# A change to a kernel

A Trainium2 kernel in raw Bass. Each change is traced through the code before it is run; then its result is given, and at the end why.

## The inputs

From the reference program:

~~~python
D_MODEL = 1024
BATCH = 1
SEQ = 512
DEPTH = 1
DEC_BATCH = 8
DEC_SEQ = 4
PAST_LEN = 4096
PAGE_SIZE = 128
N_META = 16
EPS = 1e-6
GDN_HEADS = 8
GDN_DK = 64
GDN_DV = 64
CONV_W = 4
GDN_CHUNK = 64
MLA_HEADS = 8
MLA_D_NOPE = 64
MLA_D_ROPE = 32
MLA_D_V = 64
Q_LORA = 384
KV_LORA = 256
ROPE_THETA = 10000.0
Q_BLOCK = 128
D_FF = 4 * D_MODEL
GDN_QK_W = GDN_HEADS * GDN_DK
GDN_V_W = GDN_HEADS * GDN_DV
CONV_CH = 2 * GDN_QK_W + GDN_V_W
MLA_V_W = MLA_HEADS * MLA_D_V
MIX_WIDTH = GDN_V_W + MLA_V_W
IN_SIZES = (CONV_CH, GDN_V_W, GDN_HEADS, GDN_HEADS, Q_LORA, KV_LORA, MLA_D_ROPE)
IN_COLS = CONV_CH + GDN_V_W + 2 * GDN_HEADS + Q_LORA + KV_LORA + MLA_D_ROPE
MLA_SCALE = (MLA_D_NOPE + MLA_D_ROPE) ** -0.5
kernel_name = 'hymba_gdn_mla_step'
_drawn_inputs = setup_inputs
def setup_inputs(seed: int = 0) -> dict:
    key = jax.random.key(seed)
    ks = jax.random.split(key, 24)
    f32 = jnp.float32
    n_pages = PAST_LEN // PAGE_SIZE
    n_used = DEC_BATCH * n_pages
    n_pool = (5 * n_used) // 4
    def nrm(k, shape, scale):
        return jax.random.normal(k, shape, f32) * scale
    def gain(k, shape):
        return 1.0 + 0.1 * jax.random.normal(k, shape, f32)
    page_table = jax.random.permutation(ks[6], n_pool)[:n_used].reshape(DEC_BATCH, n_pages).astype(jnp.int32)
    dt = jnp.exp(jax.random.uniform(ks[10], (DEPTH, GDN_HEADS), f32, math.log(1e-3), math.log(1e-1)))
    dt_bias = dt + jnp.log(-jnp.expm1(-dt))
    a_log = jnp.log(jax.random.uniform(ks[9], (DEPTH, GDN_HEADS), f32, 1.0, 16.0))
    return {
        'x_prompt': nrm(ks[0], (BATCH, SEQ, D_MODEL), 1.0),
        'x_sample': nrm(ks[1], (DEC_BATCH, DEC_SEQ, D_MODEL), 1.0),
        'cache_latent': nrm(ks[2], (DEPTH, n_pool, PAGE_SIZE, KV_LORA), 1.0),
        'cache_krope': nrm(ks[3], (DEPTH, n_pool, PAGE_SIZE, MLA_D_ROPE), 1.0),
        'state_conv': nrm(ks[4], (DEPTH, DEC_BATCH, CONV_W - 1, CONV_CH), 1.0),
        'state_ssm': nrm(ks[5], (DEPTH, DEC_BATCH, GDN_HEADS, GDN_DK, GDN_DV), GDN_DK ** -0.5),
        'page_table': page_table,
        'meta_tokens': nrm(ks[7], (N_META, D_MODEL), 1.0),
        'norm_mix_g': gain(ks[8], (DEPTH, D_MODEL)),
        'w_in': nrm(ks[11], (DEPTH, D_MODEL, IN_COLS), D_MODEL ** -0.5),
        'conv_w': nrm(ks[12], (DEPTH, CONV_W, CONV_CH), CONV_W ** -0.5),
        'a_log': a_log,
        'dt_bias': dt_bias,
        'gdn_norm_g': gain(ks[13], (DEPTH, GDN_DV)),
        'q_norm_g': gain(ks[14], (DEPTH, Q_LORA)),
        'w_q_b': nrm(ks[15], (DEPTH, Q_LORA, MLA_HEADS, MLA_D_NOPE + MLA_D_ROPE), Q_LORA ** -0.5),
        'kv_norm_g': gain(ks[16], (DEPTH, KV_LORA)),
        'w_kv_b': nrm(ks[17], (DEPTH, KV_LORA, MLA_HEADS, MLA_D_NOPE + MLA_D_V), KV_LORA ** -0.5),
        'w_out': nrm(ks[18], (DEPTH, MIX_WIDTH, D_MODEL), MIX_WIDTH ** -0.5),
        'norm_mlp_g': gain(ks[19], (DEPTH, D_MODEL)),
        'w_up': nrm(ks[20], (DEPTH, D_MODEL, D_FF), D_MODEL ** -0.5),
        'w_down': nrm(ks[21], (DEPTH, D_FF, D_MODEL), D_FF ** -0.5),
        'final_norm_g': gain(ks[22], (D_MODEL,)),
    }
def setup_inputs(seed=0):
    import zlib
    import numpy as np
    out = dict(_drawn_inputs(seed))
    spreads = {}
    factors = {'cache_latent': 3.067, 'cache_krope': 5.683, 'q_norm_g': 5.974}
    for name, (base, spread) in spreads.items():
        noise = np.random.default_rng([zlib.crc32(name.encode()), seed]).standard_normal(out[name].shape)
        drawn = base * np.exp(spread * noise) if base else spread * noise
        out[name] = jnp.asarray(drawn.astype(out[name].dtype))
    for name, factor in factors.items():
        out[name] = (out[name] * factor).astype(out[name].dtype)
    return out
~~~

## The kernel

This version passes the check below. Parts that the changes do not touch are left out, as marked.

~~~python
from contextlib import ExitStack
import numpy as np
import concourse.bass as bass
from concourse import mybir
F32 = mybir.dt.float32
F32R = mybir.dt.float32r
I32 = mybir.dt.int32
ALU = mybir.AluOpType
ACT = mybir.ActivationFunctionType
AX_ = mybir.AxisListType.X
P = 128
DM = 1024
DT = DM // P
NP = 528
BS, TS = 8, 4
NS = BS * TS
T = NP + NS
META = 16
# ... lines 19 to 21 left out
H = 8
DK = 64
CH = 16
NU = T // CH
NUP = NP // CH
PAIRS = H // 2
EPS = 1e-6
DN, DR = 64, 32
KV = 256
# ... lines 31 to 33 left out
NPAGE = 32
SCALE = float(DN + DR) ** -0.5
WC = 256
# ... lines 37 to 39 left out
def shape_constants():
# ... lines 41 to 80 left out
    rows = {k: np.ascontiguousarray(v.reshape(H, -1), dtype=np.float32) for k, v in r.items()}
    return big, rows
def blob(parts):
    at, where = 0, {}
# ... lines 85 to 90 left out
VEC = {}
# ... lines 92 to 95 left out
def build(nc, big_at, row_at, a):
# ... lines 97 to 101 left out
    DVE_STEP = steps_in_order("norms_inverted a_abs gates beta_negated rl_diff decay_diff or_sum or_normed "
                              "ql_copied q_padded")
    limit = nc.sbuf_usable_end
    def put(name, shape, dt, at):
        size = int(np.prod(shape[1:])) * 4
        assert at + size <= limit, (name, at + size, limit)
        return nc.alloc_sbuf_tensor_at(name, shape, dt, offset=at), at + (size + 31 & ~31)
    at = nc.sbuf_base + 31 & ~31
    nbig = sum(n for _, n in big_at.values())
    nrow = sum(n for _, n in row_at.values())
    HT, at = put("HT", [P, DT, T], F32, at)
    x_at = at
    XH, at = put("XH", [P, DT, T], F32R, at)
    XL, at = put("XL", [P, DT, T], F32R, at)
# ... lines 116 to 122 left out
    WH[1], at = put("WH1", [P, DT, WC], F32R, at)
    WL[0], at = put("WL0", [P, DT, WC], F32R, at)
    WL[1], at = put("WL1", [P, DT, WC], F32R, at)
    CST, at = put("CST", [P, nbig], F32, at)
# ... lines 127 to 135 stand in the diff
    KQT, r1 = put("KQT", [P, 8, T], F32, r0)
    MIXT, _ = put("MIXT", [P, DT, T], F32, r0)
    XS = [put(f"XS{i}", [P, DM], F32, r0 + i * DM * 4)[0] for i in range(2)]
    GM, at = put("GM", [P, DM], F32, r0 + 2 * DM * 4)
    XR, _ = put("XR", [P, 2, 5], F32, at)
    VBD, r2 = put("VBD", [P, PAIRS, NU, 2, CH], F32, r1)
    XN, _ = put("XN", [P, 5, DM], F32, r2)
    ZG, r3 = put("ZG", [P, PAIRS, T], F32, r2)
    LATT, at = put("LATT", [P, 2, T], F32, r3)
    KROPE, at = put("KROPE", [P, T], F32, at)
    spec_at = at
    SPEC, at = put("SPEC", [P, T], F32, at)
    CQ, at = put("CQ", [P, 3, T], F32, at)
    TAIL, r4 = put("TAIL", [P, 12, 48], F32, at)
    XP, CV = [None, None], [None, None]
    XPW = 3 + NP + BS * 7
# ... lines 152 to 155 left out
    CSN, at = put("CSN", [BS * 3, 12 * P], F32, at)
    CST3, conv_end = put("CST3", [P, 12, BS * 3], F32, at)
    CONVO, _ = put("CONVO", [48, 12 * P], F32, raw_at)
    LNAT, _ = put("LNAT", [P, 5, KV + DR], F32, raw_at + DT * WC * 4)
    at = r4
    AX, ATX, P1, TI, KDX, VB = [], [], [], [], [], []
    for i in range(2):
        for name, held, shape in (("AX", AX, [P, 2, P]), ("ATX", ATX, [P, P]), ("P1_", P1, [P, P]),
                                  ("TI", TI, [P, P]), ("KDX", KDX, [P, P]), ("VB", VB, [P, DK])):
            t, at = put(f"{name}{i}", shape, F32, at)
            held.append(t)
    AB2, at = put("AB2", [P, 2, P], F32, at)
    AB4, at = put("AB4", [P, 2, P], F32, at)
    B8, at = put("B8", [P, P], F32, at)
    P2, at = put("P2", [P, P], F32, at)
    P4, at = put("P4", [P, P], F32, at)
    YB, at = put("YB", [P, DK], F32, at)
    VNX, at = put("VNX", [P, PAIRS, DK], F32, at)
    VNC, at = put("VNC", [P, DK], F32, at)
    OS, at = put("OS", [P, DK], F32, at)
    SD, at = put("SD", [P, PAIRS, DK], F32, at)
    ST, at = put("ST", [P, PAIRS, DK], F32, at)
    gdn_end = at
    ROWS, at = put("ROWS", [H, nrow], F32, r4)
    SCR, at = put("SCR", [H, T], F32, at)
    BROW, at = put("BROW", [H, 3, T], F32, at)
    assert at >= conv_end
    RNR, at = put("RNR", [H, 2, T], F32, at)
    RL, at = put("RL", [P, 7, NU], F32, at)
    EGL, at = put("EGL", [P, PAIRS, NU], F32, at)
    EGLS, at = put("EGLS", [P, PAIRS, BS], F32, at)
    KBD, _ = put("KBD", [P, PAIRS, NU, 2, CH], F32, x_at)
    QBD, _ = put("QBD", [P, PAIRS, NU, 2, CH], F32, x_at + DT * T * 4)
    GW, _ = put("GW", [P, 2, NU, CH], F32, tmp_at)
    SS, at = put("SS", [P, PAIRS, BS, DK], F32, w_at)
    OR, at = put("OR", [P, NU + 1, DK], F32, at)
    W1, at = put("W1", [P, 4, DK], F32, at)
    W2, at = put("W2", [P, 4, PAIRS, DK], F32, at)
    RED, at = put("RED", [P, DK], F32, at)
    AB1C, at = put("AB1C", [P, 3, NU, CH], F32, at)
    assert at <= w_at + 4 * DT * WC * 4
    ORQ, _ = put("ORQ", [P, NU, DK], F32, x_at + DT * T * 4)
    QT, _ = put("QT", [96, H, T], F32, x_at)
    KT, _ = put("KT", [96, H, T], F32, x_at + DT * T * 4)
    VN, at = put("VN", [P, 5, H * 64], F32, r1)
    QRT, at = put("QRT", [P, T], F32, at)
    PR, PT = [None, None], [None, None]
    PR[0], at = put("PR0", [P, NP], F32, at)
    PR[1], at = put("PR1", [P, NP], F32, at)
    assert at <= r2
    PT[0], at = put("PT0", [P, 5, P], F32, r2)
    PT[1], at = put("PT1", [P, 5, P], F32, at)
# ... lines 208 to 222 stand in the diff
    SME, at = put("SME", [P, 2, 4], F32, at)
    ML, at = put("ML", [P, 2, 4], F32, at)
    WVB, at = put("WVB", [P, 2, H * 64], F32, max(at, gdn_end))
# ... lines 226 to 246 stand in the diff
    AR = [None, None]
    AR[0], at = put("AR0", [P, T], F32, at)
    AR[1], at = put("AR1", [P, T], F32, at)
    YO, _ = put("YO", [P, 5, DM], F32, r1)
    GF, at = put("GF", [P, DM], F32, r0)
    YR, at = put("YR", [P, 2, 5], F32, at)
    YTILES = [(META + P * i, P) for i in range(4)] + [(NP, NS)]
    N_STORES = 5 * 2 + 2 + 1 + BS + 2 + PAIRS
# ... lines 255 to 258 left out
    with ctx:
        made = {}
        def sem(name):
            if name not in made:
                made[name] = ctx.enter_context(nc.semaphore(name))
            return made[name]
        def ps(name, shape, dt=F32):
            return ctx.enter_context(nc.psum_tensor(name, shape, dt))
        PS = ps("PS", [P, 8, 512])
# ... lines 268 to 270 left out
        def vecs(name, k=0, rows=P):
            o, _ = VEC[name]
            return VECS[0:rows, o + k:o + k + 1]
        class Chain:
            def __init__(self, eng, name):
                self.eng, self.sem, self.n = eng, sem(name), 0
            def __call__(self, ins):
                self.n += 1
                ins.then_inc(self.sem, 1)
                self.eng.wait_ge(self.sem, self.n)
# ... lines 281 to 294 stand in the diff
        headmask = cst("headmask")
        block = ctx.enter_context(nc.Block())
        @block.sync
        def _(sp):
            sp.dma_start(ident, a["big"][:, 0:P]).then_inc(sem("ident_in"), 16)
            for i in range(5):
                n = min(P, T - P * i)
                sp.dma_start(XN[0:n, i, :], a["hin"][P * i:P * i + n, :]).then_inc(sem(f"x_in{i}"), 16)
                if i == 0:
                    sp.dma_start(GM[:, :], a["gmix"]).then_inc(sem("gm_in"), 16)
            sp.dma_start(VECS[:, :], a["vec"]).then_inc(sem("vec_in"), 16)
            def load_weights(w):
                if w >= 2:
                    sp.wait_ge(sem("w_split"), w - 1)
                sp.dma_start(RAW[w % 2][:, :, :], a["w_stream"][w]).then_inc(sem(f"w_in{w % 2}"), 16)
            load_weights(0)
            sp.dma_start(CST[:, P:], a["big"][:, P:]).then_inc(sem("cst_in"), 16)
            sp.dma_start(CSN[:, :], a["cstate"]).then_inc(sem("cstate_in"), 16)
            for w in range(1, N_IN):
                load_weights(w)
                if w == 8:
                    sp.wait_ge(sem("silu_done"), 12)
                    sp.dma_start(ROWS[:, :], a["rows"]).then_inc(sem("rows_in"), 16)
            sp.wait_ge(sem("tile_done"), 22)
            sp.wait_ge(sem("lat_done"), 2)
            sp.dma_start(PG[:, :], a["pages"].broadcast_to([P, BS * NPAGE])).then_inc(sem("pages_in"), 16)
            sp.dma_start(SS[:, :, :, :], a["sstate"]).then_inc(sem("ss_in"), 16)
            out = [0]
            def store(dst, src):
                sp.dma_start(dst, src).then_inc(sem("stored"), 16)
                out[0] += 16
            sp.wait_ge(sem("lat_rows"), 5)
            for i in range(5):
                n = min(P, NP - P * i)
                store(a["lat_p"][P * i:P * i + n, :], LNAT[0:n, i, 0:KV])
                store(a["kr_p"][P * i:P * i + n, :], LNAT[0:n, i, KV:KV + DR])
            store(a["lat_s"], LNAT[16:48, 4, 0:KV])
            store(a["kr_s"], LNAT[16:48, 4, KV:KV + DR])
            sp.wait_ge(sem("conv_rows"), 3)
            store(a["conv_p"], CONVO[13:16, :])
            for b in range(BS):
                store(a["conv_s"][b], CONVO[16 + 4 * b + 1:16 + 4 * b + 4, :])
            sp.wait_ge(sem("stored"), out[0])
            sp.dma_start(WQ[:, :, :, :], a["wq"]).then_inc(sem("wq_in"), 16)
            sp.dma_start(WKB[:, :, :], a["wkb"]).then_inc(sem("wkb_in"), 16)
            sp.wait_ge(sem("compact"), 3)
            sp.dma_start(WVB[:, :, :], a["wvb"]).then_inc(sem("wvb_in"), 16)
            sp.wait_ge(sem("st_done"), NUP + 1)
            for par in range(2):
                rows = slice(64 * par, 64 * par + 64)
                store(a["ssm_p"][:, par].rearrange("p k v -> k p v"), ST[rows, :, :])
            sp.wait_ge(sem("ss_done"), 2)
            for p in range(PAIRS):
                store(a["ssm_s"][:, p].rearrange("b q k v -> (q k) b v"), SS[:, p, :, :])
            assert out[0] == 16 * N_STORES
# ... lines 350 to 359 stand in the diff
                    sp.wait_ge(sem("res_added"), DT)
                    sp.dma_start(GF[:, :], a["gfin"]).then_inc(sem("gf_in"), 16)
            for i, (_, n) in enumerate(YTILES):
                sp.wait_ge(sem("y_rows"), i + 1)
                sp.dma_start(a["y_p"][P * i:P * i + P, :] if i < 4 else a["y_s"], YO[0:n, i, :])                    .then_inc(sem("y_stored"), 16)
            sp.wait_ge(sem("y_stored"), 16 * len(YTILES))
            sp.wait_ge(sem("stored"), out[0])
        @block.tensor
        def _(pe):
            def token_transposes(i, src, banks, signal):
                n = min(P, T - P * i)
                for g in range(2):
                    for d in range(4):
                        last = pe.transpose(PS[:, banks[g], P * d:P * d + n],
                                            src[0:n, P * (4 * g + d):P * (4 * g + d + 1)], ident[0:n, 0:n])
# ... lines 375 to 402 left out
            def spread_norm(i):
                pe.wait_ge(sem("rows_in"), 16)
                pe.wait_ge(sem("dve_step"), DVE_STEP["norms_inverted"])
# ... lines 406 to 411 left out
            def gates_to_columns():
                pe.wait_ge(sem("rows_in"), 16)
                pe.wait_ge(sem("dve_step"), DVE_STEP["gates"])
# ... lines 415 to 487 left out
                    pe.wait_ge(sem("dve_step"), DVE_STEP["beta_negated"])
# ... lines 489 to 545 left out
            def kv(u):
                if u >= 1:
                    pe.wait_ge(sem("kv_copied"), u)
                for p in range(PAIRS):
                    rows = slice(32 * p, 32 * p + 32)
# ... lines 551 to 625 left out
            for h in range(H):
                if h == 3:
                    pe.wait_ge(sem("dve_step"), DVE_STEP["or_normed"])
# ... lines 629 to 653 left out
            def new_scores(g):
                if g == 0:
                    pe.wait_ge(sem("dve_step"), DVE_STEP["q_padded"])
# ... lines 657 to 662 left out
                pe.matmul(PS[:, 7, 0:NS], QRF[:, g, :], KRN4[:, :], start=False, stop=True).then_inc(sem("new_sc"), 1)
            def new_transposes(g):
                pe.wait_ge(sem("new_exp"), g + 1)
                pe.transpose(PS[0:NS, 5, 0:P], PE_[0][:, 0:NS], ident).then_inc(sem("new_pt"), 1)
            def new_values(g):
# ... lines 668 to 670 left out
                pe.matmul(PS[:, 6, 0:KV], PTE[0][0:NS, 0, :], CNEW[:, :], start=True, stop=True)                  .then_inc(sem("new_pv"), 1)
# ... lines 672 to 683 left out
            pe.wait_ge(sem("dve_step"), DVE_STEP["ql_copied"])
# ... lines 685 to 708 left out
            def transposes(n):
# ... lines 710 to 718 left out
                pe.transpose(PS[0:META, 7, 0:nq], p[0:nq, 0:META], ident[0:nq, 0:nq]).then_inc(sem("pt_mm"), 1)
# ... lines 720 to 737 left out
            for n in range(len(STEPS) + 1):
                if n < len(STEPS):
                    transposes(n)
                if n + 3 < len(STEPS):
                    scores(n + 3)
# ... lines 743 to 803 stand in the diff
                    for c in range(2):
                        last = pe.transpose(PS[:, 5, P * (2 * c + g):P * (2 * c + g) + P], ACC[:, g, P * c:P * c + P],
                                            ident)
                last.then_inc(sem("pe_step"), 1)
                pe.wait_ge(sem("act_step"), ACT_STEP["ol_copied"])
                for h in range(H):
                    for c in range(2):
                        rhs = OLT[:, c, :, :].rearrange("p g (b h t) -> p g b h t", b=4, h=H)[:, :, :, h, :]
# ... lines 812 to 857 left out
        def _(act):
# ... lines 859 to 869 left out
            def weights_high(w):
# ... lines 871 to 873 left out
                act.activation(WH[w % 2][:, :, :], RAW[w % 2][:, :, :], ACT.Copy).then_inc(sem("w_high"), 1)
# ... lines 875 to 881 left out
            for i in range(6):
                if i < 5:
# ... lines 884 to 890 left out
                    act.activation(XR[0:n, 0, i:i + 1], XR[0:n, 0, i:i + 1], ACT.Sqrt, scale=1.0 / DM,
                                   bias=EPST[0:n, 0:1]).then_inc(sem("x_root"), 1)
                for k in (2 * i - 2, 2 * i - 1):
                    if k >= 0:
                        act.wait_ge(sem("xt_done"), k + 1)
                        act.activation(four_tiles(k, XH), transposed(k % 4, k // 2), ACT.Copy).then_inc(sem("high"), 1)
# ... lines 897 to 899 left out
            act.activation(CST3[:, :, :], PS[:, 6, 0:288].rearrange("p (m k) -> p m k", m=12),
                           ACT.Copy).then_inc(sem("act_step"), 1)
            act.wait_ge(sem("act_step"), ACT_STEP["cstate_copied"])
            def silu_out(m):
# ... lines 904 to 906 left out
                else:
                    if m == 8:
                        act.wait_ge(sem("vbd_zero"), 1)
                    for par in range(2):
                        rows = slice(64 * par, 64 * par + 64)
# ... lines 912 to 931 left out
                act.wait_ge(sem("dve_step"), DVE_STEP["a_abs"])
# ... lines 933 to 993 left out
            act.activation(RL[:, 0:3, :], PS[:, 0, 0:3 * NU].rearrange("p (x u) -> p x u", x=3),
                           ACT.Copy).then_inc(sem("act_step"), 1)
            act.wait_ge(sem("dve_step"), DVE_STEP["rl_diff"])
            link(act.activation(RL[:, 3, :], RL[:, 1, :], ACT.Exp))
            act.activation(RL[:, 5, :], RL[:, 5, :], ACT.Exp).then_inc(sem("act_step"), 1)
            act.wait_ge(sem("pe_step"), PE_STEP["egl_mm"])
            act.activation(EGL[:, :, :], PS[:, 1, 0:PAIRS * NU].rearrange("p (x u) -> p x u", x=PAIRS), ACT.Exp)
            act.activation(EGLS[:, :, :], PS[:, 1, 256:256 + PAIRS * BS].rearrange("p (x u) -> p x u", x=PAIRS),
                           ACT.Exp).then_inc(sem("act_step"), 1)
# ... lines 1003 to 1009 left out
            act.wait_ge(sem("dve_step"), DVE_STEP["decay_diff"])
            act.activation(GW[:, :, :, :], GW[:, :, :, :], ACT.Exp, scale=-1.0).then_inc(sem("act_step"), 1)
            for i in range(5):
                n = min(P, T - P * i)
                act.wait_ge(sem("lat_t"), i + 1)
                act.activation(LNAT[0:n, i, :], PS[0:n, 4 + i % 2, 0:KV + DR], ACT.Copy).then_inc(sem("lat_rows"), 1)
            for g in range(3):
                act.wait_ge(sem("conv_t"), g + 1)
                act.activation(CONVO[:, 512 * g:512 * g + 512], PS[0:48, 1 + g, :], ACT.Copy).then_inc(sem("conv_rows"), 1)
            def copy_ab2(u):
# ... lines 1020 to 1022 left out
                act.activation(AB2[:, :, :], PS[:, 0, 0:2 * P].rearrange("p (x n) -> p x n", x=2),
                               ACT.Copy).then_inc(sem("ab2_copied"), 1)
            def copy_ab4(u):
# ... lines 1026 to 1028 left out
                act.activation(AB4[:, :, :], PS[:, 2, 0:2 * P].rearrange("p (x n) -> p x n", x=2),
                               ACT.Copy).then_inc(sem("ab4_copied"), 1)
            def copy_b8(u):
# ... lines 1032 to 1034 left out
                act.activation(B8[:, :], PS[:, 2, 0:P], ACT.Copy).then_inc(sem("b8_copied"), 1)
            def copy_kv(u):
# ... lines 1037 to 1040 left out
                act.activation(VB[u % 2][:, :], PS[:, 3, P:P + DK], ACT.Copy,
                               scale=RL[:, 0, u:u + 1]).then_inc(sem("kv_copied"), 1)
            def scale_qs(u):
                act.wait_ge(sem("qs_mm"), u + 1)
                act.activation(OS[:, :], PS[:, 7, 0:DK], ACT.Copy, scale=RL[:, 3, u:u + 1]).then_inc(sem("os_done"), 1)
# ... lines 1046 to 1058 left out
            act.wait_ge(sem("dve_step"), DVE_STEP["or_sum"])
            act.activation(RL[:, 0, :], RL[:, 0, :], ACT.Sqrt, scale=1.0 / DK, bias=EPSC).then_inc(sem("act_step"), 1)
# ... lines 1061 to 1065 left out
            for h in range(H):
                if h == 4:
                    act.wait_ge(sem("gdn_out"), 5)
                    act.wait_ge(sem("pe_step"), PE_STEP["cnew_t"])
                    act.activation(CNEW[:, :], PS[0:NS, 2, 0:KV], ACT.Copy).then_inc(sem("act_step"), 1)
# ... lines 1071 to 1076 left out
                act.activation(KT[DN:DN + DR, h, :], KROPE[0:DR, :], ACT.Copy).then_inc(sem("k_copied"), 1)
# ... lines 1078 to 1081 left out
            def new_copy(g):
                act.wait_ge(sem("new_pt"), g + 1)
                act.activation(PTE[0][0:NS, 0, :], PS[0:NS, 5, 0:P], ACT.Copy).then_inc(sem("new_ptc"), 1)
            for i, (k0, n) in enumerate(KBLOCKS):
                act.wait_ge(sem("v_nat"), i + 1)
                act.activation(VN[0:n, i, :], PS[0:n, i % 4, :], ACT.Copy).then_inc(sem("v_copied"), 1)
# ... lines 1088 to 1093 left out
            def exps(n):
# ... lines 1095 to 1100 left out
                src = PS[:, 2 * (n % 3):2 * (n % 3) + 2, :].rearrange("p b n -> p (b n)")
                act.activation(PR[n % 2][0:nq, 0:META + P * i], src[0:nq, 512 - META:512 + P * i], ACT.Exp,
                               bias=sx[:, 1:2], scale=SCALE, accum_out=sx[:, 2:3]).then_inc(sem("exp_done"), 1)
            def copy_pt(n):
# ... lines 1105 to 1109 left out
                if i:
                    act.activation(PT[n % 2][:, 0:i, 0:nq],
                                   PS[:, 6, 0:P * i].rearrange("p (k q) -> p k q", q=P)[:, :, 0:nq], ACT.Copy)
                act.activation(PT[n % 2][0:META, 4, 0:nq], PS[0:META, 7, 0:nq], ACT.Copy).then_inc(sem("pt_copied"), 1)
            exps(0)
            exps(1)
            for n in range(len(STEPS)):
# ... lines 1117 to 1146 stand in the diff
            weights_high(N_IN)
            act.wait_ge(sem("pe_step"), PE_STEP["ol_t"])
            act.activation(OLT[:, :, :, :], PS[:, 5, :].rearrange("p (c g q) -> p c g q", c=2, g=2),
                           ACT.Copy).then_inc(sem("act_step"), 1)
            act.wait_ge(sem("pe_step"), PE_STEP["os_mm"])
            act.activation(MIXT[:, PAIRS:DT, NP:T], PS[:, 6, 0:4 * NS].rearrange("p (x t) -> p x t", x=PAIRS),
                           ACT.Copy).then_inc(sem("act_step"), 1)
            act.wait_ge(sem("act_step"), ACT_STEP["os_copied"])
            for d in range(PAIRS, DT):
                act.activation(XH[:, d, META:], MIXT[:, d, META:], ACT.Copy).then_inc(sem("high"), 1)
            for w in (1, 2):
                weights_high(N_IN + w)
            for d in range(DT):
                act.wait_ge(sem("res_added"), d + 1)
                act.activation(NH[:, d, META:], HT[:, d, META:], ACT.Copy, scale=vecs("g_mlp", d)).then_inc(sem("high"), 1)
# ... lines 1162 to 1166 left out
            def a_high(g, j):
# ... lines 1168 to 1170 left out
                act.activation(AH[:, j, META:], AR[j % 2][:, META:], ACT.Copy).then_inc(sem("a_high"), 1)
# ... lines 1172 to 1181 left out
            for i, (_, n) in enumerate(YTILES):
# ... lines 1183 to 1189 left out
                act.activation(YR[0:n, 0, i:i + 1], YR[0:n, 0, i:i + 1], ACT.Sqrt, scale=1.0 / DM,
                               bias=EPST[0:n, 0:1]).then_inc(sem("y_root"), 1)
        @block.vector
        def _(dve):
# ... lines 1194 to 1202 left out
            def invert(name):
                dve.wait_ge(sem("root"), ROOT[name])
                cols = slice(META if name == "mlp" else 0, T)
                dve.reciprocal(RSTD[:, cols], RSTD[:, cols]).then_inc(sem("rstd"), 1)
                dve.wait_ge(sem("rstd"), ROOT[name])
            def invert_norms():
                dve.wait_ge(sem("act_step"), ACT_STEP["rn_root"])
                link(dve.reciprocal(RNR[:, :, :], RNR[:, :, :]))
                dve.tensor_scalar(RNR[:, 0, :], RNR[:, 0, :], DK ** -0.5, None, ALU.mult).then_inc(sem("dve_step"), 1)
# ... lines 1212 to 1235 left out
            def gates_abs():
                dve.wait_ge(sem("act_step"), ACT_STEP["a_biased"])
                link(dve.tensor_scalar(BROW[:, 2, :], SCR[:, :], -1.0, None, ALU.mult))
                dve.tensor_tensor(BROW[:, 2, :], BROW[:, 2, :], SCR[:, :], ALU.max).then_inc(sem("dve_step"), 1)
            def gates_sums():
# ... lines 1241 to 1252 left out
                last.then_inc(sem("dve_step"), 1)
                dve.tensor_scalar(SCR[:, :], BROW[:, 0, :], -1.0, None, ALU.mult).then_inc(sem("dve_step"), 1)
# ... lines 1255 to 1313 left out
            dve.tensor_tensor(RL[:, 5, :], RL[:, 2, :], RL[:, 1, :], ALU.subtract).then_inc(sem("dve_step"), 1)
# ... lines 1315 to 1330 left out
            dve.tensor_scalar(GW[:, 0, :, :], GW[:, 0, :, :], 0.0, None, ALU.max).then_inc(sem("dve_step"), 1)
# ... lines 1332 to 1343 left out
            for j in range(4):
                rows = slice(32 * j, 32 * j + 32)
# ... lines 1346 to 1460 left out
            dve.tensor_reduce(RL[:, 0, :], ORQ[:, :, :], AX_, ALU.add).then_inc(sem("dve_step"), 1)
# ... lines 1462 to 1464 left out
            dve.tensor_tensor(OR[:, 0:NU, :], OR[:, 0:NU, :], RL[:, 0, :].unsqueeze(2).broadcast_to([P, NU, DK]),
                              ALU.mult).then_inc(sem("dve_step"), 1)
            rope = cst("rope")
            def gate_outputs(b):
# ... lines 1469 to 1471 left out
                for u2 in range(2):
                    nq = 4 if b < 4 else 2 - u2
                    for par in range(2):
                        src, dst = slice(64 * u2, 64 * u2 + 64), slice(64 * par, 64 * par + 64)
                        o = PS[src, O_BANKS[b], :].rearrange("p (q x y t) -> p x q y t", q=4, x=PAIRS,
                                                             y=2)[:, :, 0:nq, par, :]
                        cols = [t[dst, 0:PAIRS, P * b:].rearrange("p x (u t) -> p x u t", t=CH)
# ... lines 1479 to 1481 left out
            for h in range(H):
# ... lines 1483 to 1485 left out
                for (c, n), b in zip(LATE, (2 * (h % 2), 2 * (h % 2) + 1)):
                    dve.tensor_tensor(QT[DN:DN + DR, h, c:c + n], PS[64:96, b, 0:n], rope[64:96, c:c + n], ALU.mult)
                    last = dve.tensor_tensor(QRT[64:96, c:c + n], PS[96:128, b, 0:n], rope[96:128, c:c + n], ALU.mult)
                link(last)
                dve.tensor_tensor(QT[DN:DN + DR, h, META:], QT[DN:DN + DR, h, META:], QRT[64:96, META:],
# ... lines 1491 to 1495 left out
            for c in range(2):
                src = PS[:, 1, 256 * c:256 * c + 256].rearrange("p (h g b t) -> p g b h t", h=H, g=2, b=4)
                for g in range(2):
                    for b in range(4):
                        last = dve.tensor_copy(QF[:, g, c, 32 * b:32 * b + 32].rearrange("p (h t) -> p h t", h=H),
                                               src[:, g, b])
            last.then_inc(sem("dve_step"), 1)
# ... lines 1503 to 1509 stand in the diff
                dve.wait_ge(sem("new_sc"), g + 1)
                o, _ = big_at["newmask"]
                link(dve.tensor_tensor(PS[:, 7, 0:NS], PS[:, 7, 0:NS], CST[:, o + NS * g:o + NS * g + NS], ALU.add))
                link(dve.tensor_reduce(ML[:, g, 0:1], PS[:, 7, 0:NS], AX_, ALU.max))
                dve.tensor_scalar(ML[:, g, 3:4], ML[:, g, 0:1], -SCALE, None, ALU.mult).then_inc(sem("new_max"), 1)
                dve.wait_ge(sem("new_pv"), g + 1)
                dve.tensor_copy(ACC[:, g, :], PS[:, 6, 0:KV]).then_inc(sem("new_acc"), 1)
            causal = cst("causal")
            def maxima(n):
# ... lines 1519 to 1523 left out
                src = PS[:, 2 * (n % 3):2 * (n % 3) + 2, :].rearrange("p b n -> p (b n)")
                c = 512 - META if i == 0 else 512 + P * (i - 1)
                diagonal = src[0:nq, c:c + nq]
                link(dve.tensor_tensor(diagonal, diagonal, causal[0:nq, 0:nq], ALU.add))
                sx = SMX[0:nq, n % 3, :]
                link(dve.tensor_reduce(sx[:, 0:1], src[0:nq, 512 - META:512 + P * i], AX_, ALU.max))
                dve.tensor_scalar(sx[:, 1:2], sx[:, 0:1], -SCALE, None, ALU.mult).then_inc(sem("pmax_done"), 1)
# ... lines 1531 to 1538 left out
            def prompt_out(n):
# ... lines 1540 to 1542 left out
                rows = slice(64 * (h % 2), 64 * (h % 2) + 64)
                dve.tensor_copy(MIXT[rows, PAIRS + h // 2, q0:q0 + nq], PS[64:128, 7, 0:nq]).then_inc(sem("po_copied"), 1)
# ... lines 1545 to 1547 left out
            for n in range(len(STEPS)):
                if n + 1 < len(STEPS):
                    scale_p(n + 1)
                if n + 3 < len(STEPS):
                    maxima(n + 3)
# ... lines 1553 to 1566 stand in the diff
                dve.tensor_scalar(s[:, 1:2], s[:, 1:2], -SCALE, None, ALU.mult).then_inc(sem("ce_max"), 1)
            def accumulate(n):
# ... lines 1569 to 1585 stand in the diff
                                  ALU.mult).then_inc(sem("acc_scaled"), 1)
            for d in range(DT):
                dve.wait_ge(sem("high"), HALF0["out"] + d + 1)
                low(XL[:, d, META:], MIXT[:, d, META:], XH[:, d, META:]).then_inc(sem("split"), 1)
                if d == PAIRS - 1:
# ... lines 1591 to 1644 left out
        def _(pool):
# ... lines 1646 to 1656 left out
            def own_parts(u):
# ... lines 1658 to 1664 left out
                pool.tensor_tensor(P1[u % 2][:, :], AX[u % 2][:, 0, :], ident, ALU.add).then_inc(sem("p1_done"), 1)
# ... lines 1666 to 1677 left out
            pool.memset(QRF[:, :, :], 0.0).then_inc(sem("q_zeroed"), 1)
            def gather(n):
                for b in range(4):
                    pool.indirect_dma_start(CN[n % 4][b][:, :, :].rearrange("p r d -> p (r d)"), None, KEYS,
                                            bass.IndirectOffsetOnAxis(IDX[:, 4 * n + b:4 * n + b + 1], 0))\
                        .then_inc(sem(f"cn_in{n % 4}_{b}"), 16)
            pool.wait_ge(sem("idx_done"), 1)
            pool.wait_ge(sem("o_t"), 5)
            pool.wait_ge(sem("stored"), 16 * N_STORES)
            gather(0)
            pool.wait_ge(sem("pe_step"), PE_STEP["ql_mm"])
            gather(1)
# ... lines 1690 to 1705 stand in the diff
    def chunks(w):
        return w.reshape(DT, P, -1, WC).transpose(2, 1, 0, 3)
    def columns(v):
        return v.reshape(-1, P).T
    w = w_in[0]
    q_at = 2048 + 2 * H
    r_at = q_at + QL + KV
    zero = np.zeros((DM, 24), w.dtype)
    special = [w[:, r_at:r_at + DR], w[:, r_at + 16:r_at + DR], w[:, r_at:r_at + 16], w[:, 2048:2056], zero,
# ... lines 1715 to 1720 left out
    wq = np.concatenate([wq, wq[..., DN + 16:], wq[..., DN:DN + 16]], -1)
# ... lines 1722 to 1745 left out
def kernel(**inputs):
# ... lines 1747 to 1749 left out
    big, rows = shape_constants()
# ... lines 1751 to 1760 left out
~~~

## The check

Each version is built for the chip and then run in the instruction-level simulator with its race detector on. The run must end, and the outputs must be finite and agree with the reference within bounds. A version can fail by a data race, a semaphore race, a deadlock, NaN or inf, wrong values, a read of memory that it has not written, or a refusal by the build. The simulator fills memory that was never written with NaN and refuses most reads of bytes that still belong to an earlier tile.

## Change 1, to the kernel above

~~~diff
--- before.py
+++ after.py
@@ -127,9 +127,10 @@
     VECS, at = put("VECS", [P, NVEC], F32, at)
     tmp_at = at
     TMP, at = put("TMP", [P, 2, T], F32, at)
-    PG, idx_at = put("PG", [P, BS * NPAGE], I32, at)
-    IDX, _ = put("IDX", [P, BS * NPAGE // 4], I32, idx_at)
+    PG, _ = put("PG", [P, BS * NPAGE], I32, at)
     RSTD, at = put("RSTD", [P, T], F32, at)
+    IDX, _ = put("IDX", [P, BS * NPAGE // 4], I32, at - BS * NPAGE)
+    QXR, _ = put("QXR", [P, 2, P], F32, at - BS * NPAGE - 2 * P * 4)
     EPST, at = put("EPST", [P, 1], F32, at)
     EPSC = EPST[:, 0:1]
     r0 = at
@@ -208,15 +209,14 @@
     SMX, at = put("SMX", [P, 3, 4], F32, at)
     KRN4, at = put("KRN4", [P, NS], F32, at)
     CNEW, at = put("CNEW", [NS, KV], F32, at)
-    OLT, at = put("OLT", [P, 2, 2, P], F32, at)
     assert at <= r3
     WQ, at = put("WQ", [P, 3, H, P], F32, raw_at)
     WKB, at = put("WKB", [P, 2, H * DN], F32, at)
     assert at <= w_at
-    KRN, PE_, PTE = [], [], []
+    PE_, PTE = [], []
     at = r4
     for i in range(2):
-        for name, held, shape in (("KRN", KRN, [P, 4, 4, DR]), ("PE", PE_, [P, 512]), ("PTE", PTE, [P, 4, P])):
+        for name, held, shape in (("PE", PE_, [P, 512]), ("PTE", PTE, [P, 4, P])):
             t, at = put(f"{name}{i}", shape, F32, at)
             held.append(t)
     ACC, at = put("ACC", [P, 2, KV], F32, at)
@@ -226,21 +226,19 @@
     wvb_end = at
     QF, at = put("QF", [P, 2, 2, P], F32, spec_at)
     QRF, at = put("QRF", [P, 2, P], F32, at)
+    QX, at = put("QX", [P, 2, 8, P], F32, at)
     assert at <= r4
     rows_of = 4 * (KV + DR) * 4
     cn_at = [[x + rows_of * b for b in range(4)] for x in (w_at, w_at + 4 * rows_of, x_at + 4 * rows_of, r1)]
     cn_at[1][3] = wvb_end
     CN = [[put(f"CN{i}_{b}", [P, 4, KV + DR], F32, cn_at[i][b])[0] for b in range(4)] for i in range(4)]
     assert cn_at[1][2] + rows_of <= w_at + 4 * DT * WC * 4
-    CT, at = [None] * 9, x_at
-    for i in range(9):
-        CT[i], at = put(f"CT{i}", [P, 512], F32, at)
-    assert at <= x_at + 4 * 4 * (KV + DR) * 4
+    xt_at = [[x_at + rows_of * b for b in range(4)], [tmp_at, r1 + 4 * rows_of, r3, wvb_end + rows_of]]
+    XT = [[put(f"XT{i}_{b}", [P, 4, KV + DR], F32, xt_at[i][b])[0] for b in range(4)] for i in range(2)]
+    OLT, at = put("OLT", [P, 2, 2, P], F32, r3 + rows_of)
+    assert at <= spec_at
     WKBT, at = put("WKBT", [DN, H, KV], F32, w_at + 4 * 4 * (KV + DR) * 4)
     assert at <= w_at + 4 * DT * WC * 4
-    CT_BANKS = (0, 1, 2, 7)
-    CT_DVE = {0: 1, 2: 2, 4: 3, 6: 4}
-    CT_ACT = {1: 1, 3: 2, 5: 3, 7: 4, 8: 5}
     NH, at = put("NH", [P, DT, T], F32R, r1)
     NL, at = put("NL", [P, DT, T], F32R, at)
     AH, AL = XH, XL
@@ -281,14 +279,6 @@
         SQ0 = {"qk": 0, "cq": 8, "ckv": 11, "mlp": 13}
         ROOT = {"cq": 1, "ckv": 2, "mlp": 3}
         HALF0 = {"out": 10, "mlp": 18}
-        def wait_copied(eng, n, u):
-            if u in CT_DVE:
-                eng.wait_ge(sem("ct_dve"), 4 * n + CT_DVE[u])
-            else:
-                eng.wait_ge(sem("ct_act"), 5 * n + CT_ACT[u])
-        def wait_scored(eng, n, u):
-            if n >= 0:
-                eng.wait_ge(sem("ct_used"), 3 * n + (1 if u < 4 else 2 if u < 8 else 3))
         def norm_banks(i):
             return (4, 5) if i == 0 or i % 2 else (6, 7)
         ident, ones = cst("ident"), cst("ones")
@@ -350,10 +340,18 @@
             sp.wait_ge(sem("o_t"), 5)
             sp.wait_ge(sem("stored"), out[0])
             sp.dma_start(WKBT[:, :, :], a["wkbt"]).then_inc(sem("wkbt_in"), 16)
+            sp.wait_ge(sem("dve_step"), DVE_STEP["q_padded"])
+            for i in range(4):
+                for l in range(4):
+                    for g in range(2):
+                        sp.dma_start(QX[32 * i:32 * i + 32, g, l::4, :], QF[32 * l:32 * l + 32, g, :, :])\
+                            .then_inc(sem("qx_in"), 16)
+                if i:
+                    sp.dma_start(QXR[32 * i:32 * i + 32, :, :], QXR[0:32, :, :]).then_inc(sem("qx_in"), 16)
             sp.wait_ge(sem("k_mm"), H)
             load_weights(N_IN)
             sp.wait_ge(sem("ce_pv"), 15)
-            sp.wait_ge(sem("ct_used"), 16 * 3)
+            sp.wait_ge(sem("xs_done"), 16)
             for w in range(N_IN + 1, NW):
                 load_weights(w)
                 if w == N_IN + N_OUT + 3:
@@ -743,61 +741,44 @@
                 if n >= 1:
                     prompt_values(n - 1)
             pe.wait_ge(sem("po_copied"), len(STEPS))
-            def cache_transposes(n, u):
-                x = 9 * n + u
-                if x >= 4:
-                    wait_copied(pe, (x - 4) // 9, (x - 4) % 9)
-                if u == 8:
-                    pe.wait_ge(sem("kr_packed"), n + 1)
-                elif u < 4:
-                    pe.wait_ge(sem(f"cn_in{n % 4}_{u}"), 16 * (n // 4 + 1))
-                for j in range(4):
-                    src = CN[n % 4][u % 4][:, j, P * (u // 4):P * (u // 4) + P] if u < 8 else KRN[n % 2][:, j, :, :]
-                    last = pe.transpose(PS[:, CT_BANKS[x % 4], P * j:P * j + P], src, ident)
-                last.then_inc(sem("ct_mm"), 1)
-            def cache_scores(n, c):
-                if c == 0 and n >= 2:
+            def cache_scores(n):
+                if n == 0:
+                    pe.wait_ge(sem("qx_in"), 16 * 35)
+                if n >= 2:
                     pe.wait_ge(sem("ce_exp"), n - 1)
-                g, bank = n // 8, 3 + n % 2
-                for b in range(4):
-                    wait_copied(pe, n, 4 * c + b)
-                for b in range(4):
-                    last = pe.matmul(PS[32 * b:32 * b + 32, bank, :], QF[:, g, c, 32 * b:32 * b + 32], CT[4 * c + b][:, :],
-                                     start=(c == 0), stop=False)
-                last.then_inc(sem("ct_used"), 1)
-            def cache_rope_scores(n):
-                wait_copied(pe, n, 8)
-                pe.matmul(PS[:, 3 + n % 2, :], QRF[:, n // 8, :], CT[8][:, :], start=False,
-                          stop=True).then_inc(sem("ct_used"), 1)
+                pe.wait_ge(sem("xt_made"), 4 * n + 4)
+                g, c = n // 8, P * (n % 2)
+                for m in range(9):
+                    for r in range(4):
+                        rows = slice(32 * r, 32 * r + 32)
+                        for b in range(4):
+                            cols = slice(32 * b, 32 * b + 32)
+                            q = QX[rows, g, m, cols] if m < 8 else QXR[rows, g, cols]
+                            last = pe.matmul(PS[cols, r, c:c + P], q, XT[n % 2][b][rows, :, 32 * m:32 * m + 32],
+                                             start=(m == 0), stop=(m == 8))
+                last.then_inc(sem("xs_done"), 1)
             def cache_p(n):
                 pe.wait_ge(sem("ce_exp"), n + 1)
-                if n >= 1:
-                    pe.wait_ge(sem("ce_ptc"), n)
+                if n >= 2:
+                    pe.wait_ge(sem("ce_ptc"), n - 1)
                 for j in range(4):
-                    last = pe.transpose(PS[:, 5, P * j:P * j + P], PE_[n % 2][:, P * j:P * j + P], ident)
+                    last = pe.transpose(PS[:, 4 + n % 2, P * j:P * j + P], PE_[n % 2][:, P * j:P * j + P], ident)
                 last.then_inc(sem("ce_pt"), 1)
             def cache_values(n):
                 pe.wait_ge(sem("ce_ptc"), n + 1)
-                if n >= 1:
-                    pe.wait_ge(sem("acc_done"), n)
+                if n >= 2:
+                    pe.wait_ge(sem("acc_done"), n - 1)
                 for j in range(4):
                     for b in range(4):
-                        last = pe.matmul(PS[32 * b:32 * b + 32, 6, 0:KV], PTE[n % 2][:, j, 32 * b:32 * b + 32],
+                        last = pe.matmul(PS[32 * b:32 * b + 32, 6 + n % 2, 0:KV], PTE[n % 2][:, j, 32 * b:32 * b + 32],
                                          CN[n % 4][b][:, j, 0:KV], start=(j == 0), stop=(j == 3))
                 last.then_inc(sem("ce_pv"), 1)
             for n in range(17):
-                for u in range(9):
-                    if n < 16:
-                        cache_transposes(n, u)
-                    if n >= 1 and u == 1:
-                        cache_scores(n - 1, 1)
-                        cache_rope_scores(n - 1)
-                    if n < 16 and u == 5:
-                        cache_scores(n, 0)
-                    if n >= 1 and u == 6:
-                        cache_p(n - 1)
-                    if n >= 1 and u == 8:
-                        cache_values(n - 1)
+                if n < 16:
+                    cache_scores(n)
+                if n >= 1:
+                    cache_p(n - 1)
+                    cache_values(n - 1)
             def sample_outputs():
                 for g in range(2):
                     pe.wait_ge(sem("acc_scaled"), g + 1)
@@ -1117,30 +1098,26 @@
                 copy_pt(n)
                 if n + 2 < len(STEPS):
                     exps(n + 2)
-            def cache_copy(n, u):
-                act.wait_ge(sem("ct_mm"), 9 * n + u + 1)
-                wait_scored(act, n - 1, u)
-                act.activation(CT[u][:, :], PS[:, CT_BANKS[(9 * n + u) % 4], :], ACT.Copy).then_inc(sem("ct_act"), 1)
             def cache_exp(n):
                 act.wait_ge(sem("ce_max"), n + 1)
                 if n >= 2:
                     act.wait_ge(sem("ce_pt"), n - 1)
                 s = SME[:, n % 2, :]
                 act.activation(s[:, 3:4], s[:, 0:1], ACT.Exp, scale=SCALE)
-                act.activation(PE_[n % 2][:, :], PS[:, 3 + n % 2, :], ACT.Exp, bias=s[:, 1:2], scale=SCALE,
+                src = PS[:, 0:4, P * (n % 2):P * (n % 2) + P].rearrange("p a (j k) -> p j a k", j=4)
+                act.activation(PE_[n % 2][:, :].rearrange("p (j a k) -> p j a k", j=4, a=4), src, ACT.Exp,
+                               bias=s[:, 1:2], scale=SCALE,
                                accum_out=s[:, 2:3]).then_inc(sem("ce_exp"), 1)
             for n in range(17):
-                for u in range(9):
-                    if n < 16 and u in CT_ACT:
-                        cache_copy(n, u)
-                    if n >= 1 and u == 4:
-                        cache_exp(n - 1)
-                    if n >= 1 and u == 7:
-                        act.wait_ge(sem("ce_pt"), n)
-                        if n >= 3:
-                            act.wait_ge(sem("ce_pv"), n - 2)
-                        act.activation(PTE[(n - 1) % 2][:, :, :], PS[:, 5, :].rearrange("p (j q) -> p j q", j=4),
-                                       ACT.Copy).then_inc(sem("ce_ptc"), 1)
+                if n >= 1:
+                    act.wait_ge(sem("ce_pt"), n)
+                    if n >= 3:
+                        act.wait_ge(sem("ce_pv"), n - 2)
+                    act.activation(PTE[(n - 1) % 2][:, :, :],
+                                   PS[:, 4 + (n - 1) % 2, :].rearrange("p (j q) -> p j q", j=4),
+                                   ACT.Copy).then_inc(sem("ce_ptc"), 1)
+                if n < 16:
+                    cache_exp(n)
             for d in range(PAIRS):
                 act.activation(XH[:, d, META:], MIXT[:, d, META:], ACT.Copy).then_inc(sem("high"), 1)
             act.wait_ge(sem("ce_pv"), 16)
@@ -1503,7 +1480,9 @@
             for g in range(2):
                 for b in range(4):
                     c0 = NP + 16 * g + 4 * b
-                    last = dve.tensor_copy(QRF[32 * b:32 * b + 32, g, 32 * b:32 * b + 32].rearrange(
+                    dve.tensor_copy(QRF[32 * b:32 * b + 32, g, 32 * b:32 * b + 32].rearrange(
+                        "p (h t) -> p h t", h=H), QT[DN:DN + DR, :, c0:c0 + TS])
+                    last = dve.tensor_copy(QXR[0:32, g, 32 * b:32 * b + 32].rearrange(
                         "p (h t) -> p h t", h=H), QT[DN:DN + DR, :, c0:c0 + TS])
             last.then_inc(sem("dve_step"), 1)
             for g in range(2):
@@ -1553,14 +1532,16 @@
                 if n >= 1:
                     prompt_out(n - 1)
             prompt_out(len(STEPS) - 1)
-            def cache_copy(n, u):
-                dve.wait_ge(sem("ct_mm"), 9 * n + u + 1)
-                wait_scored(dve, n - 1, u)
-                dve.tensor_copy(CT[u][:, :], PS[:, CT_BANKS[(9 * n + u) % 4], :]).then_inc(sem("ct_dve"), 1)
+            def cache_turn(n, b):
+                dve.wait_ge(sem(f"cn_in{n % 4}_{b}"), 16 * (n // 4 + 1))
+                if n >= 2:
+                    dve.wait_ge(sem("xs_done"), n - 1)
+                dve.transpose(XT[n % 2][b][:, :, :].rearrange("p j d -> p (j d)"),
+                              CN[n % 4][b][:, :, :].rearrange("p j d -> p (j d)")).then_inc(sem("xt_made"), 1)
             def cache_max(n):
                 g, s = n // 8, SME[:, n % 2, :]
-                dve.wait_ge(sem("ct_used"), 3 * n + 3)
-                link(dve.tensor_reduce(s[:, 1:2], PS[:, 3 + n % 2, :], AX_, ALU.max))
+                dve.wait_ge(sem("xs_done"), n + 1)
+                link(dve.tensor_reduce(s[:, 1:2], PS[:, 0:4, P * (n % 2):P * (n % 2) + P], mybir.AxisListType.XY, ALU.max))
                 link(dve.tensor_tensor(s[:, 1:2], s[:, 1:2], ML[:, g, 0:1], ALU.max))
                 link(dve.tensor_tensor(s[:, 0:1], ML[:, g, 0:1], s[:, 1:2], ALU.subtract))
                 link(dve.tensor_copy(ML[:, g, 0:1], s[:, 1:2]))
@@ -1569,17 +1550,17 @@
                 g, s = n // 8, SME[:, n % 2, :]
                 dve.wait_ge(sem("ce_pv"), n + 1)
                 link(dve.scalar_tensor_tensor(ML[:, g, 1:2], ML[:, g, 1:2], s[:, 3:4], s[:, 2:3], ALU.mult, ALU.add))
-                dve.scalar_tensor_tensor(ACC[:, g, :], ACC[:, g, :], s[:, 3:4], PS[:, 6, 0:KV], ALU.mult,
+                dve.scalar_tensor_tensor(ACC[:, g, :], ACC[:, g, :], s[:, 3:4], PS[:, 6 + n % 2, 0:KV], ALU.mult,
                                          ALU.add).then_inc(sem("acc_done"), 1)
                 dve.wait_ge(sem("acc_done"), n + 1)
-            for n in range(17):
-                for u in range(9):
-                    if n < 16 and u in CT_DVE:
-                        cache_copy(n, u)
-                    if n >= 1 and u == 3:
+            for n in range(18):
+                for b in range(4):
+                    if n < 16:
+                        cache_turn(n, b)
+                    if 1 <= n < 17 and b == 2:
                         cache_max(n - 1)
-                    if n >= 1 and u == 8:
-                        accumulate(n - 1)
+                    if n >= 2 and b == 1:
+                        accumulate(n - 2)
             for g in range(2):
                 link(dve.reciprocal(ML[:, g, 2:3], ML[:, g, 1:2]))
                 dve.tensor_scalar(ACC[:, g, :], ACC[:, g, :], ML[:, g, 2:3], None,
@@ -1690,16 +1671,9 @@
             pool.wait_ge(sem("pv_done"), len(STEPS))
             gather(2)
             gather(3)
-            for n in range(16):
-                if n >= 2:
-                    pool.wait_ge(sem("ct_mm"), 9 * (n - 1))
-                for b in range(4):
-                    pool.wait_ge(sem(f"cn_in{n % 4}_{b}"), 16 * (n // 4 + 1))
-                    last = pool.tensor_copy(KRN[n % 2][:, :, b, :], CN[n % 4][b][:, :, KV:KV + DR])
-                last.then_inc(sem("kr_packed"), 1)
-                if 1 <= n < 13:
-                    pool.wait_ge(sem("ce_pv"), n)
-                    gather(n + 3)
+            for n in range(1, 13):
+                pool.wait_ge(sem("ce_pv"), n)
+                gather(n + 3)
 def laid_out(x_prompt, x_sample, cache_latent, cache_krope, state_conv, state_ssm, page_table, meta_tokens,
              norm_mix_g, w_in, conv_w, a_log, dt_bias, gdn_norm_g, q_norm_g, w_q_b, kv_norm_g, w_kv_b, w_out,
              norm_mlp_g, w_up, w_down, final_norm_g):
~~~

### Trace

1. The hunks in order.
 - Layout: `IDX` moves to the last 256 bytes of `RSTD`; `QXR` (1024 bytes) sits just below it.
 - `OLT` leaves r2..r3; the `KRN` tiles go, so `PE_`, `PTE`, `ACC`, `SME`, `ML`, `WVB` shift.
 - New `QX` follows `QRF`; two sets of four `XT` tiles replace `CT`; `OLT` goes to r3+`rows_of`.
 - Sync: 35 DMAs on `qx_in`, and `xs_done` replaces `ct_used`.
 - Tensor: scores as 32x32 tiles into banks 0..3, P transposes in banks 4/5, values in 6/7.
 - Scalar: `CT` copies go; exp reads four banks. Vector: `QXR` fill, `cache_turn`, XY max, accumulate one trip later. Pool: the rope packing goes.

2. Bytes near `RSTD` (2240 bytes). `PG` is 0..1024, `QXR` 960..1984, `IDX` 1984..2240. `QXR` meets 64 bytes of `PG`, but `PG` only feeds `IDX`, which is built well before the q_padded step. Can `IDX` hit a live norm? The pages load waits `tile_done` 22 and `lat_done` 2, after the input norms; the next norm is mlp, after the cache. `XT1_0` spans tmp_at..+4608 and TMP is 4480, so it takes `RSTD` bytes 0..128, clear of `QXR` and `IDX`.

3. `QX` is 2*8*128*4 = 8192 bytes. `QF` 2048 plus `QRF` 1024 gives 3072, and 3072+8192 = 11264. r4 - spec_at = 2240+6720+2304 = 11264, so `assert at <= r4` holds exactly. The bytes beneath are SPEC, CQ and TAIL. Sync has already waited `conv_rows`, and q_padded follows the Q projections that read CQ.

4. XT places. r1+18432..23040 is r2+512..r2+5120; `PT0` and `PT1` end at r2+5120, and `SMX`, `KRN4`, `CNEW` start after. The first vector write there follows `prompt_out(len(STEPS)-1)`, after the prompt values. r3..+4608 covers LATT and 128 bytes of KROPE, both used before the prompt attention. `OLT` is r3+4608..6656, below spec_at = r3+6720. `XT[0]` ends at x_at+18432, where `CN2_0` starts.

5. Region after r4. `PE_`/`PTE` take 8192, `ACC` ends at 10240, `ML` at 10304, below gdn_end = r4+14080, so `WVB` is 14080..18176, `CN1_3` to 22784, `XT1_3` to 27392. That is 4288 above the old `CN1_3` end of 23104. `nbig` is not printed, so the total cannot be formed; `put` asserts it. `ACC` now overlays AB4, B8, P2 and P4 rather than SD and ST; those are finished chunk scratch.

6. `QX` contents. `QX[32i.., g, l::4]` takes `QF[32l.., g, :]`: m = l+4c holds feature 128c+32l+x = 32m+x. Shapes are [32,2,128] on both sides. The vector fill writes `QXR[0:32]` at all 128 columns; three copies fill the other quadrants. The count is 32+3 = 35, matching `16 * 35`, and only the full total is waited on, so sharing the semaphore is harmless.

7. Turn. The vector transpose works on independent 32x32 blocks, as the Trainium skill's Vector engine page says. A row of 288 is nine blocks, so `XT[32r+x, j, 32m+y] = CN[32r+y, j, 32m+x]`. With stationary `QX[rows,g,m,cols]`, bank r column 32j+y is token 32r+y of row j. The exp view `p a (j k) -> p j a k` writes to j*128+32a+k, the order `PTE[:, j]` and `CN[:, j]` need. m = 8 covers columns 256..287, the rope part. The skill gives no fp32 limit for this transpose; both dimensions divide by 32.

8. PSUM groups. Row tile r writes only bank r, so different row tiles never share a bank. Each bank x quadrant has one open group, m 0..8. `start` clears bits across the bank, but the other parity's 128 columns belong to a finished group and keep their data. Values groups sit in separate quadrants.

9. Waits, first trips. Vector n=0: turn(0,0..3), `xt_made` 4. Tensor scores(0) gives `xs_done` 1. Vector n=1: turns 0..2, max(0), turn(1,3), `xt_made` 8. Scores(1), then cache_p(0) on `ce_exp` 1, then values(0) on `ce_ptc` 1. Vector n=2: accumulate(0) on `ce_pv` 1, max(1) on `xs_done` 2.
 Middle, n=8: scores(8) needs `xt_made` 36, whose trip needs `ce_pv` 7 (values(6), tensor trip 7) and `xs_done` 8. Both come earlier. Scalar does copy(7) then exp(8); copy(7) needs cache_p(7), issued after scores(8).
 Last: trip 16 gives accumulate(14) and max(15); trip 17 gives accumulate(15), reaching 16. Nothing cycles.

10. Slots. turn(n) waits `xs_done` n-1, so scores(n-2) has left the tile. `gather(n+3)` waits `ce_pv` n, values(n-1), which follows turn(n-1) through the scores. exp(n) writes SME slot n%2 after max(n), which follows accumulate(n-2). Bank 4+n%2 waits `ce_ptc` n-1 and bank 6+n%2 waits `acc_done` n-1, the right previous users. After the loop, scalar writes `XH` having seen `ce_max` 16, hence `xs_done` 16.

11. Same-bank access between engines. Max(n-1) is in front of turn(n,3) on the vector engine, so scores(n), needing `xt_made` 4n+4, follow it. What of exp(n-1)? scores(n) wait only `ce_exp` n-1, which is exp(n-2). So exp(n-1) may read banks 0..3 in one column half while the tensor engine writes the other half. The bytes differ, but the skill's PSUM page makes the same bank x quadrant at once an error. No semaphore orders this pair.

12. Does it meet in time? exp(n-1) starts at `ce_max`, just as turn(n,3) starts. By the skill's per-element rates, turn(n,3) streams 1152 elements at 0.96 GHz, 1.2 us or more. Exp is a one-column activation plus 512 elements, about 0.8 to 0.9 us. The scalar copy(n-2) ahead needs only transposes issued right after scores(n-1), and overlaps the max chain. The read thus normally ends before the writes, by a narrow margin.

13. Operands. The matmul's moving operand is [32,4,32] for a 128-column output, equal counts. The max reads PSUM in three dimensions, with a single PSUM input. The query stationary and XT share rows.

14. Weighing. Indices, counts, lifetimes and slot waits close. Space rests on unseen constants. The riskiest new access is exp(n-1) against scores(n) in banks 0..3: bytes are disjoint and turn(n,3) before `xt_made` keeps them apart in time, although no wait does. The forecast is a pass, with a bank conflict the leading alternative.

Verdict before the run: it passes the check (chance of passing: 66 in 100).

### Result

The version failed with a data race.

~~~text
PsumBankConflict: PSUM bank conflict (core 0): PE WRITE(PS) and the earlier Activation READ(PS) both use PSUM bank 0, partitions 0-31, and nothing orders them: the earlier instruction is Activation instruction #549 and engine PE is only synchronized with Activation instructions through #547.
Prior Instruction I-11727 : ACT Activation out=[dt.float32@PE0_141_set:[[512, 128], [1, 512]], dt.float32@SME_146_set+2:[[8, 128], [1, 1]]] in=[dt.float32@PS_set:[[4096, 128], [32, 4], [512, 4], [1, 32]], dt.float32@SME_146_set+1:[[8, 128], [1, 1]], 0.10206207261596575, 0] func=ActivationFunctionType.Exp  update:S[ce_exp]++1
Current Instruction I-4294 :  PE Matmult wait:S[xt_made]>=8 out=[dt.float32@PS_set+128:[[4096, 32], [1, 128]]] in=[dt.float32@XT1_0_172_set:[[1152, 32], [288, 4], [1, 32]], dt.float32@QX_151_set:[[2048, 32], [1, 32]]] start_tensor_calc=True stop_tensor_calc=False tile_size=(32, 32) tile_position=(0, 0) 
~~~

## Trying a fix

Step 11 found it. Activation #549, the `Exp` into `PE0` that increments `ce_exp`, is exp(0); the matmul waiting `xt_made` >= 8 and writing `PS_set+128` is scores(1). Waiting on `ce_exp` n, from n=1, makes exp(n-1) finish first; only `cache_scores` writes these banks in the loop.

~~~diff
--- before.py
+++ after.py
@@ -745,6 +745,6 @@
                 if n == 0:
                     pe.wait_ge(sem("qx_in"), 16 * 35)
-                if n >= 2:
-                    pe.wait_ge(sem("ce_exp"), n - 1)
+                if n >= 1:
+                    pe.wait_ge(sem("ce_exp"), n)
                 pe.wait_ge(sem("xt_made"), 4 * n + 4)
                 g, c = n // 8, P * (n % 2)
~~~

scores(n) now follow exp(n-1), which also keeps max(n) from reading banks 0..3 beside exp(n-1). No cycle arises: exp(n-1) needs max(n-1), transposes cache_p(n-2) and values(n-2) for the accumulate before that max, all issued before scores(n). Banks 4 to 7 already wait for their readers. The remaining risk is a later fault in the output phase, where lines are left out; a pass is likely. Chance of passing: 86 in 100.

The patched version passed the check.

The pass confirms that the missing order was the fault that the check reported, and the check found no second one behind it; the patched version was not run on a chip. The patch cures it and gives up the overlap of exp(n-1) with scores(n), so the alternating column halves no longer buy one. "also keeps max(n) from reading" adds nothing: accumulate(n-1), ahead of max(n), already waits for `ce_pv` n, which follows exp(n-1).

## Why change 1 failed

The rule is in the Trainium skill's PSUM page: two engines need an order per bank and 32-partition quadrant, not per address. The old kernel alternated whole banks, `3 + n % 2`, so its wait for exp(n-2) was enough.

A chip does not arbitrate or stall here: the page measures error 1004 on every execute where such streams overlapped, and mostly wrong data for the colliding reader. Whether they overlap here is not run.

The trace in hindsight. Step 11 found the fault: "No semaphore orders this pair." Steps 12 and 14 then dismissed it: "turn(n,3) before `xt_made` keeps them apart in time, although no wait does." Estimated durations were taken for an order, while the check asks for one made by semaphores.

Step 8 closed the two column halves on "keep their data", which settles the `has_written` bits and not the bank conflict.

Step 9 holds. In vector trip 8, accumulate(6) waits for `ce_pv` 7 and max(7) for `xs_done` 8, both ahead of turn(8,3). It shows that nothing deadlocks, and says nothing about exp(n-1) against scores(n). The patched version's stronger wait closes no cycle either.

To carry over. When double buffering moves from separate PSUM banks to column halves of the same banks, require that waits, directly or through other instructions, order any two engines' accesses to one bank and 32-partition quadrant. An estimate that one finishes sooner closes nothing.
